# A change to a kernel

A Trainium2 kernel in raw Bass. Each change is traced through the code before it is run; then its result is given, and at the end why.

## The inputs

From the reference program:

~~~python
D_MODEL = 1024
BATCH = 1
SEQ = 128
DEPTH = 2
DEC_BATCH = 1
DEC_SEQ = 512
PAST_LEN = 128
GRID_W = 64
H_A = 4
DK_A = 128
DV_A = 128
CONV_K = 3
CHUNK = 64
H_B = 4
DQK_B = 64
DV_B = 2 * DQK_B
H_C = 8
NOPE_C = 128
ROPE_C = 64
V_C = 128
Q_LORA = 384
KV_LORA = 256
D_FF = 2816
N_EXPERTS = 8
TOP_K = 2
D_FF_EXPERT = 1408
ROPE_BASE = 10000.0
Q_BLOCK = 128
EPS = 1e-6
EVEN_IN_SIZES = (H_A * DK_A, H_A * DK_A, H_A * DV_A, H_A * DV_A, H_A, H_A, H_A, H_A,
                 H_B * 2 * DQK_B, H_B * 2 * DQK_B, H_B * DV_B)
EVEN_IN = sum(EVEN_IN_SIZES)
ODD_IN = Q_LORA + KV_LORA + ROPE_C
kernel_name = 'hybrid_deltanet_diffattn_mla_dit_step'
f32 = jnp.float32
~~~

The reference program's inputs, by name, type and shape:

~~~text
x_prompt: float32 [1, 128, 1024]
x_sample: float32 [1, 512, 1024]
state_delta: float32 [1, 1, 2, 4, 128, 128]
cache_diff_k: float32 [1, 1, 4, 128, 128]
cache_diff_v: float32 [1, 1, 4, 128, 128]
cache_mla_ckv: float32 [1, 1, 128, 256]
cache_mla_krope: float32 [1, 1, 128, 64]
c: float32 [1, 1024]
c_ctx: float32 [1024]
mod_w: float32 [2, 1024, 6144]
mod_b: float32 [2, 6144]
norm_mix: float32 [2, 1024]
norm_ffn: float32 [2, 1024]
final_norm: float32 [1024]
ev_w_in: float32 [1, 1024, 3600]
ev_conv_w: float32 [1, 3, 1536]
ev_a_log: float32 [1, 2, 4]
ev_dt_bias: float32 [1, 2, 4]
ev_onorm: float32 [1, 128]
ev_lambda: float32 [1, 4, 64]
ev_subln: float32 [1, 128]
ev_w_out: float32 [1, 1024, 1024]
ffn_w_gu: float32 [1, 1024, 5632]
ffn_w_down: float32 [1, 2816, 1024]
od_w_in: float32 [1, 1024, 704]
od_q_norm: float32 [1, 384]
od_kv_norm: float32 [1, 256]
od_w_uq: float32 [1, 384, 1536]
od_w_ukv: float32 [1, 256, 2048]
od_w_out: float32 [1, 1024, 1024]
moe_router: float32 [1, 1024, 8]
moe_w_gu: float32 [1, 8, 1024, 2816]
moe_w_down: float32 [1, 8, 1408, 1024]
~~~

## The kernel

This version passes the check below. Parts that the changes do not touch are left out, as marked.

~~~python
from contextlib import ExitStack
import numpy as np
import concourse.bass as bass
from concourse import mybir
ALU = mybir.AluOpType
ACT = mybir.ActivationFunctionType
AX = mybir.AxisListType
F32 = mybir.dt.float32
U32 = mybir.dt.uint32
I32 = mybir.dt.int32
F32R = mybir.dt.float32r
P = 128
D = 1024
KD = D // P
# ... lines 15 to 17 left out
T = SEQ + DEC_SEQ
NT = T // P
HT = T // 2
# ... lines 21 to 24 left out
ROPE = 64
FC = 2816 // P
NE = 8
EC = 1408 // P
WS = 5
WB = 2048
# ... lines 31 to 47 left out
assert C_ROT - C_NEG == WB
# ... lines 49 to 51 left out
class Ring:
    def __init__(self, slots):
        self.slots, self.used, self.stages = slots, [0] * slots, {}
    def plan(self, stage, each, turns=1):
# ... lines 56 to 58 left out
    def use(self, stage, j, turn=0):
        before, per, _, _ = self.stages[stage]
        s = j % self.slots
        return s, turn * per[s] + before[s] + j // self.slots
class Steps:
    def __init__(self, eng, sem):
        self.eng, self.sem, self.n, self.off = eng, sem, 0, 0
    def did(self, ins):
        ins.then_inc(self.sem, 1)
        self.n += 1
    def sync(self):
        self.eng.wait_ge(self.sem, self.n + self.off)
# ... lines 71 to 96 left out
def program(nc, I, O):
    with ExitStack() as ctx:
        def sb(name, shape, dt=F32):
            return ctx.enter_context(nc.sbuf_tensor(name, shape, dt))
        def sem(name):
            return ctx.enter_context(nc.semaphore(name))
        with ExitStack() as plain:
            cst = plain.enter_context(nc.sbuf_tensor("cst", [P, CST], F32))
            wring = plain.enter_context(nc.sbuf_tensor("wring", [P, WS, WB], F32))
            hT = plain.enter_context(nc.sbuf_tensor("hT", [P, KD, T], F32))
# ... lines 107 to 109 left out
        wring_x = sb("wring_x", [P, WS, WB], F32R)
        hT_x, tmp_x = sb("hT_x", [P, KD * T], F32R), sb("tmp_x", [P, KD * T], F32R)
        arena_x = sb("arena_x", [P, 25600 - 1024], F32R)
        wslot = [wring[:, s, :] for s in range(WS)] + [cst[:, C_NEG:C_ROT]]
        wslot_x = [wring_x[:, s, :] for s in range(WS)] + [cst_x[:, C_NEG:C_ROT]]
# ... lines 115 to 137 left out
        def pair(slot, n=HT):
            return ps[:, slot, :].rearrange("p (b n) -> p b n", b=2)[:, :, 0:n]
# ... lines 140 to 147 left out
        def exact(base, *shape):
            names = "abc"[:len(shape)]
            return arena_x[:, base:base + int(np.prod(shape))].rearrange(
                f"p ({' '.join(names)}) -> p {' '.join(names)}", **dict(zip(names, shape)))
# ... lines 152 to 168 left out
        Sst = [hT[:, :, :].rearrange("p k t -> p (k t)")[:, i * 1024:(i + 1) * 1024] for i in range(2)]
# ... lines 170 to 176 left out
        mrow = hT[:, 3, P:T]
        fh = [v.rearrange("p (k t) -> p k t", k=KD) for v in (tmp_x[:, :], hT_x[:, :])]
        actT = chunks(0, FC, T)
        hhi, hlo = exact(0, NT, D), exact(5120, NT, D)
        whi = [exact(10240, 3, WB)[:, s, :] for s in range(3)] + [exact(0, 3, WB)[:, s, :] for s in range(3)]
        ahi, alo = exact(16384, EC, IT), exact(19200, EC, IT)
        sel = exact(22016, NT, IT)
        hrow = [tmp[:, t * D:(t + 1) * D] for t in range(4)] + [arena[:, 23296:24320]]
        yrow = [tmp[:, h * 1024:(h + 1) * 1024].rearrange("p (m n) -> p m n", m=2) for h in range(2)]
        xt = tmp[:, 2048:4096].rearrange("p (m c) -> p m c", m=2)
        yg = chunks(0, 2 * NT, D)
        xg = hT_x[:, 0:4096].rearrange("p (q r n) -> p q r n", q=4, r=2)
        act_x = exact(0, FC, T)
        act_lead = ([fh[i][:, k, :] for i in range(2) for k in range(KD)] + [exact(21504, 4, T)[:, k, :] for k in range(4)]
                    + [exact(FC * T, 2, T)[:, k, :] for k in range(2)])
# ... lines 192 to 197 stand in the diff
        pC = tmp[:, 0:2 * T].rearrange("p (b t) -> p b t", b=2)
        aC = tmp[:, 2 * T:4 * T].rearrange("p (b t) -> p b t", b=2)
        qraw = tmp[:, 4 * T:6 * T].rearrange("p (b t) -> p b t", b=2)
        g_, beta, gcum, glast, eg, ed, el = (dsm[:, i, :, :, :] for i in range(7))
        w_full = [sem(f"w_full{s}") for s in range(WS + 1)]
        ps_full = [sem(f"ps_full{s}") for s in range(4)]
        ps_free = [sem(f"ps_free{s}") for s in range(4)]
        end_full = [sem(f"end_full{s}") for s in range(4)]
        end_free = [sem(f"end_free{s}") for s in range(4)]
        act_step = sem("act_step")
        dve_step = sem("dve_step")
        consts_in, x_in, caches_in, mla_caches_in, state_in = (
            sem(n) for n in ("consts_in", "x_in", "caches_in", "mla_caches_in", "state_in"))
        csilu_ready, crow_ready, lam_ready, modA_ready = (
            sem(n) for n in ("csilu_ready", "crow_ready", "lam_ready", "modA_ready"))
        sq_ready, hs_ready, h_ready = (sem(n) for n in ("sq_ready", "hs_ready", "h_ready"))
        conv_ready, qkv_ready, cn_sq, cn_out = (sem(n) for n in ("conv_ready", "qkv_ready", "cn_sq", "cn_out"))
        gate_in, gate_e, gate_l, g_ready = (sem(n) for n in ("gate_in", "gate_e", "gate_l", "g_ready"))
        decay_in, decay_out = sem("decay_in"), sem("decay_out")
        x_init, eb_ready, diag_ready, xt_ready, pool_step = (
            sem(n) for n in ("x_init", "eb_ready", "diag_ready", "xt_ready", "pool_step"))
        z_out, z_in, x_ready, x_out, xc_in = ([sem(f"{n}{d}") for d in range(2)]
                                              for n in ("z_out", "z_in", "x_ready", "x_out", "xc_in"))
        cm_ready = [sem(f"cm_ready{lv}") for lv in (5, 6)]
        mx_ready, a_ready = sem("mx_ready"), sem("a_ready")
        gb_ready, e_in, e_out, c_ready, dt_ready = (
            sem(n) for n in ("gb_ready", "e_in", "e_out", "c_ready", "dt_ready"))
        s_zero, r_ready, vd_ready = sem("s_zero"), sem("r_ready"), sem("vd_ready")
        os_ready, od_ready, on_ready = sem("os_ready"), sem("od_ready"), sem("on_ready")
        top_ready, top_exp = sem("top_ready"), sem("top_exp")
        hhi_ready, oh_ready, items_ready, sel_ready, silu_ready = (
            sem(n) for n in ("hhi_ready", "oh_ready", "items_ready", "sel_ready", "silu_ready"))
        hrow_ready, slot_ready, rows_dma, y_rows_out, rows_back, x_rows_in, xhi_ready, w_used = (
            sem(n) for n in ("hrow_ready", "slot_ready", "rows_dma", "y_rows_out", "rows_back", "x_rows_in", "xhi_ready", "w_used"))
        yg_in = [sem(f"yg_in{t}") for t in range(NT)]
        ya_ready, yc_ready, fsq_ready, out_ready = (
# ... lines 234 to 239 stand in the diff
        kv_out, state_out, mla_out, y_out = (sem(n) for n in ("kv_out", "state_out", "mla_out", "y_out"))
        astep = Steps(nc.scalar, act_step)
        R = Ring(4)
        plan_b, plan_c = attention_plan(H, 2), attention_plan(HC, 1)
        rope_order = [("P", 0)] + [x for c in range(1, 8) for x in (("P", c), ("R", c - 1))] + [("R", 7)]
        uq_order = [("P", 0)] + [x for c in range(1, 4) for x in (("P", c), ("R", c - 1))] + [("R", 3)]
# ... lines 246 to 265 left out
        for stage, each, turns in (
                ("lam", 2, 1), ("mod", 4, MOD_FIRST // 2), ("norm0", 1, 1), ("qkv", 12, 1), ("z", 4, 1), ("gat", 1, 1),
# ... lines 268 to 278 left out
        def slot_use(stage, j, turn=0):
            if stage in R_end.stages:
                return *R_end.use(stage, j, turn), end_full, end_free
            return *R.use(stage, j, turn), ps_full, ps_free
        def filled(last, stage, j, turn=0):
            s, _, written, _ = slot_use(stage, j, turn)
            last.then_inc(written[s], 1)
        def freed(last, stage, j, turn=0):
            s, _, _, free = slot_use(stage, j, turn)
            last.then_inc(free[s], 1)
        def take(stage, j, turn=0):
            s, n, _, free = slot_use(stage, j, turn)
            if not (isinstance(n, int) and n == 0):
                nc.tensor.wait_ge(free[s], n)
            return s
        def full(eng, stage, j, turn=0):
            s, n, written, _ = slot_use(stage, j, turn)
            eng.wait_ge(written[s], n + 1)
            return s
        def done(eng, stage, j, turn=0):
            s, n, _, free = slot_use(stage, j, turn)
            eng.wait_ge(free[s], n + 1)
        loads = {
            "mod": (I["w_mod"][0:MOD_FIRST], WB, 2, MOD_FIRST // 2, lambda j: ("mod", j)),
            "qkv": (I["w_ev"][0:6], WB, 6, 1, lambda j: ("qkv", 2 * j + 1)),
            "z": (I["w_ev"][6:8], WB, 2, 1, lambda j: ("z", 2 * j + 1)),
            "gat": (I["w_evg"], KD * 16, 1, 1, lambda j: ("gat", 0)),
            "qk": (I["w_ev"][8:12], WB, 4, 1, lambda j: ("qk", rope_order.index(("P", 2 * j + 1)))),
            "vb": (I["w_ev"][12:14], WB, 2, 1, lambda j: ("vb", NT - 1)),
            "mod2": (I["w_mod"][MOD_FIRST:MODS], WB, MODS - MOD_FIRST, 1,
                     lambda j: ("tri", TRI.index(("mA", j))) if j < MOD_SCAN else
                     ("scan", STEP.index(("mA", j))) if j < MOD_END else ("omod", OMOD.index(("mA", j)))),
            "eo": (I["w_eo"], WB, 2, 2, lambda j: ("eo", 2 * j + 1)),
            "fgu": (I["w_gu"], WB, FC, 1, lambda j: ("fgu", 2 * j + 1)),
            "fdn": (I["w_dn"], LK * P, 4, 4, lambda j: ("fdn", j // 2)),
            "oi": (I["w_oi"], WB, 3, 1, lambda j: ("oi", 2 * j + 1)),
            "uqn": (I["w_uq"][0:2], 1536, 2, 1, lambda j: ("uqn", 4 * j + 3)),
            "uqr": (I["w_uq"][2:3], 1536, 1, 1, lambda j: ("uqr", uq_order.index(("P", 3)))),
            "kn": (I["w_ukv"][0:1], WB, 1, 1, lambda j: ("kn", HC - 1)),
            "vv": (I["w_ukv"][1:2], WB, 1, 1, lambda j: ("vv", NT)),
            "oo": (I["w_oo"], WB, 2, 2, lambda j: ("oo", 2 * j + 1)),
            "rt": (I["w_rt"], 64, 1, 1, lambda j: ("rt", 0)),
            "moe": (None, WB, EC + 6, ITEMS, None),
# ... lines 322 to 324 left out
        place = {what: i for i, what in enumerate(order)}
        def wuse(stage, j, turn=0):
            if stage != "moe":
                i = place[stage, j, turn]
                return i % WS, i // WS
            s = j % (WS + 1)
            before = (len(order) - s + WS - 1) // WS if s < WS else 0
            per = (EC + 6 - s + WS) // (WS + 1)
            return s, turn * per + before + j // (WS + 1)
        def block(stage, j, turn=0):
            s, n = wuse(stage, j, turn)
            nc.tensor.wait_ge(w_full[s], 16 * (n + 1))
            return wring[:, s, :]
        def load(sync, stage, j, turn=0, expert=0):
            dram, size, each, _, _ = loads[stage]
            s, n = wuse(stage, j, turn)
# ... lines 341 to 355 left out
            sync.dma_start(wslot[s][:, 0:size], src.rearrange("a p n -> p (a n)")).then_inc(w_full[s], 16)
# ... lines 357 to 395 left out
        def load_moe(sync, j, turn, expert):
            s, n = wuse("moe", j, turn)
# ... lines 398 to 406 left out
            if j < EC:
                src, size = I["w_mgu"][bass.ds(expert * EC + j, 1), :, :], WB
            else:
                half, part = (j - EC) // 3, (j - EC) % 3
                size = wsize(j)
                src = I["w_mdn"][bass.ds(expert * 2 + half, 1), :, part * WB:part * WB + size]
            sync.dma_start(wslot[s][:, 0:size], src.rearrange("a p n -> p (a n)")).then_inc(w_full[s], 16)
# ... lines 414 to 437 left out
        def store_y(sync, half, turn):
            done(sync, "moe", ITEM.index(f"dn{half}"), turn)
            sync.dma_start(
                rows_dram[bass.ds(turn * IT, IT), half * 512:(half + 1) * 512].rearrange("(m p) c -> p m c", p=P),
                yrow[half]).then_inc(y_rows_out, 16)
        def expert_of(sync, item):
            return sync.value_load(item_expert[0:1, bass.ds(item, 1)], min_val=0, max_val=NE - 1)
        def mm(out, lhsT, rhs, first, last):
            return nc.tensor.matmul(out, lhsT, rhs, start=first, stop=last)
        def pe_linear(stage, j, turn, weights, source, n=HT, h_base=None):
            s = take(stage, j, turn)
            out = pair(s, n)
            nk = len(weights)
            for half in range(2):
                for k in range(nk):
                    if half == 0 and h_base is not None:
                        nc.tensor.wait_ge(h_ready, h_base + k + 1)
                    last = mm(out[:, half, :], weights[k], source(k, half * n, half * n + n), k == 0, k == nk - 1)
            last.then_inc(ps_full[s], 1)
            return s
        def pe_first(stage, chunks_, h_base):
            weights, slots = [cols(block(stage, c // 2), KD, 256, c % 2) for c in range(chunks_)], []
            for k in range(KD):
                nc.tensor.wait_ge(h_ready, h_base + k + 1)
                for c in range(chunks_):
                    if k == 0:
                        slots.append(take(stage, c))
                    for half in range(2):
                        last = mm(pair(slots[c])[:, half, :], weights[c][k], from_h(k, half * HT, half * HT + HT),
# ... lines 467 to 469 left out
        def from_h(k, a, b):
            return hT[:, k, a:b]
        def cols(w, nk, width, c):
            return [w[:, k * width + c * P:k * width + (c + 1) * P] for k in range(nk)]
        def pe_lam():
            nc.tensor.wait_ge(consts_in, 16 * 4)
            nc.tensor.wait_ge(lam_ready, 1)
            for i in range(2):
                s = take("lam", i)
                mm(ps[:, s, 0:1], cst[0:64, C_ONE:C_ONE + P], lam_pr[:, i:i + 1], True, True).then_inc(ps_full[s], 1)
        def pe_mod_rows(w, s):
            for r in range(2):
                for g in range(4):
                    k = 4 * r + g
                    last = mm(ps[32 * g:32 * g + 32, s, 0:256], crow[:, k * 32:(k + 1) * 32],
                              w[:, k * 256:(k + 1) * 256], r == 0, r == 1)
            return last
        def pe_mod_cols(buf, s):
            for j in range(2):
                last = mm(ps[:, s, 2 * j:2 * j + 2], mrow[:, buf * 256 + j * P:buf * 256 + (j + 1) * P],
# ... lines 490 to 496 left out
        def pe_mod():
            nc.tensor.wait_ge(crow_ready, 1)
            for i in range(MOD_FIRST // 2):
                for j in range(2):
                    w, s = block("mod", j, i), take("mod", j, i)
                    filled(pe_mod_rows(w, s), "mod", j, i)
                for j in range(2):
                    done(nc.tensor, "mod", j, i)
                    s = take("mod", 2 + j, i)
                    filled(pe_mod_cols(j, s), "mod", 2 + j, i)
# ... lines 507 to 529 left out
        def act_norm(act, n, x_done, meanwhile=lambda: None):
# ... lines 531 to 535 left out
            astep.then(nc.scalar.activation(rstd[:, :].rearrange("p (b n) -> p b n", b=2), pair(s), ACT.Ln,
                                            bias=eps, scale=1.0 / D))
            freed(nc.scalar.activation(rstd[:, :], rstd[:, :], ACT.Exp, scale=-0.5), f"norm{n}", 0)
            if n < 4:
                m = (0, 3, 6, 9)[n]
                act.wait_ge(modA_ready, n + 1)
                for k in range(KD):
                    act.wait_ge(hs_ready, 8 * n + k + 1)
                    if n == 1:
                        for a, b, c in SEGS:
                            nc.scalar.activation(fh[0][:, k, a:b], hT[:, k, a:b], ACT.Identity,
                                                 bias=modcol[:, m * 16 + 2 * k + c:m * 16 + 2 * k + c + 1])
                    for a, b, c in SEGS:
                        last = nc.scalar.activation(hT[:, k, a:b], hT[:, k, a:b], ACT.Identity,
                                                    bias=modcol[:, m * 16 + 2 * k + c:m * 16 + 2 * k + c + 1])
                    last.then_inc(h_ready, 1)
        def pe_norm(n):
            s = take(f"norm{n}", 0)
            for k in range(KD):
                nc.tensor.wait_ge(sq_ready, 8 * n + k + 1)
                for half in range(2):
                    last = nc.tensor.matmul(pair(s)[:, half, :], ones, tc[:, k, half * HT:(half + 1) * HT],
                                            start=(k == 0), stop=(k == KD - 1))
            filled(last, f"norm{n}", 0)
        def dve_norm(dve, st, n):
# ... lines 561 to 563 left out
            for k in range(KD):
                for a, b, c in (SEGS if n < 4 else ((0, T, 0),)):
                    A = modA[:, n, k, c:c + 1] if n < 4 else wsm[:, S_NORM + 32 + k:S_NORM + 33 + k]
                    last = nc.vector.scalar_tensor_tensor(hT[:, k, a:b], xc[:, k, a:b], A, rstd[:, a:b],
# ... lines 568 to 575 left out
        def act_colnorm(act, stage, groups, base, scale, squared=False):
# ... lines 577 to 579 left out
            for four in range(0, len(groups), 4):
                gs = range(four, min(four + 4, len(groups)))
                for g in gs:
                    s = full(act, stage, g)
                    last = nc.scalar.activation(tc[:, first[g], :].rearrange("p (b n) -> p b n", b=2), pair(s), ACT.Ln,
# ... lines 585 to 587 left out
                for g in gs:
                    s, _ = R.use(stage, g)
                    nc.scalar.activation(tc[:, first[g], :], tc[:, first[g], :], ACT.Exp, scale=-0.5
                                         ).then_inc(ps_free[s], 1)
        def pe_colnorm(stage, groups, base):
            i = 0
            for g, group in enumerate(groups):
                s = take(stage, g)
                nc.tensor.wait_ge(cn_sq, base + i + len(group))
                for half in range(2):
                    for c in range(len(group)):
                        last = mm(pair(s)[:, half, :], ones, tc[:, i + c, half * HT:(half + 1) * HT],
# ... lines 600 to 602 left out
        def dve_colnorm(dve, st, stage, groups):
            i = 0
            for g, group in enumerate(groups):
                done(dve, stage, g)
                for src, dst, w in group:
                    last = nc.vector.scalar_tensor_tensor(dst, src, w, tc[:, i, :], ALU.mult, ALU.mult)
                last.then_inc(cn_out, 1)
                i += len(group)
        l2_groups = [[(qkvT[:, c, :], qkvT[:, c, :], P ** -0.5 if c < H else 1.0)] for c in range(8)]
        obn_groups = [[(hT[:, H + h, :], hT[:, H + h, :], wsm[:, S_SUBLN:S_SUBLN + 1])] for h in range(H)]
        mla_groups = [[(cq[:, c, :], cq[:, c, :], wsm[:, S_QN + c:S_QN + c + 1]) for c in range(3)],
# ... lines 614 to 627 stand in the diff
                    last = mm(ps[:, s, t * 16:(t + 1) * 16], hT[:, k, t * P:(t + 1) * P], w[:, k * 16:(k + 1) * 16],
                              k == 0, k == KD - 1)
            last.then_inc(ps_full[s], 1)
            for j, (what, c) in enumerate(rope_order):
                if what == "P":
                    if c % 2 == 0:
                        w = block("qk", c // 2)
                    pe_linear("qk", j, 0, cols(w, KD, 256, c % 2), from_h)
                else:
                    done(nc.tensor, "qk", rope_order.index(("P", c)))
                    s = take("qk", j)
                    mm(ps[:, s, 0:DEC_SEQ], rot, qkraw[:, c % 2, SEQ:T], True, True).then_inc(ps_full[s], 1)
            pe_colnorm("l2", l2_groups, 0)
            w = [block("vb", 0), block("vb", 1)]
            for t in range(NT):
                s = take("vb", t)
                for b in range(2):
                    for k in range(KD):
# ... lines 646 to 653 stand in the diff
                nc.scalar.activation(raw[:, 2 + HT:2 + T], ps[:, s, 512:512 + HT], ACT.Copy).then_inc(ps_free[s], 1)
                act.wait_ge(conv_ready, c + 1)
                nc.scalar.activation(qkvT[:, c, 0:SEQ], cv[:, 0:SEQ], ACT.Silu)
                nc.scalar.activation(qkvT[:, c, SEQ:T], cv[:, SEQ + 1:T + 1], ACT.Silu).then_inc(qkv_ready, 1)
            for c in range(4):
                s = full(act, "z", c)
                nc.scalar.activation(zT[:, c, :].rearrange("p (b n) -> p b n", b=2), pair(s), ACT.Silu
# ... lines 661 to 673 left out
            for c in range(8):
                j = rope_order.index(("P", c))
                if c >= 2:
                    done(act, "qk", rope_order.index(("R", c - 2)))
                s = full(act, "qk", j)
                nc.scalar.activation(qkraw[:, c % 2, :].rearrange("p (b n) -> p b n", b=2), pair(s), ACT.Copy,
                                     scale=64 ** -0.5 if c < H else 1.0).then_inc(ps_free[s], 1)
        def dve_rope(st, raw_in, dst, s, prompt=True):
            nc.vector.tensor_copy(dst[:, 0:SEQ], raw_in[:, 0:SEQ])
            nc.vector.tensor_tensor(dst[:, SEQ:T], raw_in[:, SEQ:T], cos, ALU.mult)
# ... lines 684 to 690 stand in the diff
                cw = wsm[:, S_CONV + 3 * c:S_CONV + 3 * c + 3]
                st.then(nc.vector.tensor_scalar(cv, raw[:, 0:641], cw[:, 0:1], None, ALU.mult))
                st.then(nc.vector.scalar_tensor_tensor(cv, raw[:, 1:642], cw[:, 1:2], cv, ALU.mult, ALU.add))
                nc.vector.scalar_tensor_tensor(cv, raw[:, 2:643], cw[:, 2:3], cv, ALU.mult, ALU.add
                                               ).then_inc(conv_ready, 1)
            s = full(dve, "gat", 0)
            nc.vector.tensor_copy(gates_sb[:, :], ps[:, s, 0:80]).then_inc(ps_free[s], 1)
# ... lines 698 to 726 left out
        def attention(heads, streams, stage, order, scores, values, probs, turned, item_base, stat):
            items = attention_items(heads)
            at = {x: j for j, x in enumerate(order)}
# ... lines 730 to 732 left out
            def pe():
                for j, (what, i, st_) in enumerate(order):
                    h, t = items[i]
                    blocks = (0,) if t == 0 else tuple(range(1, NT + 1))
                    if what == "scores":
                        s = take(stage, j)
                        if t == 0:
                            terms = scores(h, t, st_, 0, P)
                            for n, (q, k) in enumerate(terms):
                                last = mm(ps[:, s, 0:P], q, k, n == 0, n == len(terms) - 1)
                        else:
                            for half in range(2):
                                terms = scores(h, t, st_, P + half * HT, P + (half + 1) * HT)
                                for n, (q, k) in enumerate(terms):
                                    last = mm(pair(s)[:, half, :], q, k, n == 0, n == len(terms) - 1)
# ... lines 748 to 753 left out
                    else:
                        done(nc.tensor, stage, at[("turn", i, 0)])
                        s = take(stage, j)
                        for n, b in enumerate(blocks):
                            last = mm(ps[:, s, 0:P], values(h, b), turned(i)[:, n * P:(n + 1) * P],
                                      n == 0, n == len(blocks) - 1)
                    last.then_inc(ps_full[s], 1)
            def view(i, ap, s):
                if items[i][1] == 0:
                    return ps[:, s, 0:P], ap[:, 0:P]
                return pair(s), ap.rearrange("p (b n) -> p b n", b=2)
            def dve(eng, st):
                for i in range(len(items) + 2):
# ... lines 767 to 788 left out
                    if i >= 2:
                        h, t = items[i - 2]
                        s = full(eng, stage, at[("values", i - 2, 0)])
                        nc.vector.tensor_copy(hT[:, stat + h, t * P:(t + 1) * P], ps[:, s, 0:P]
                                              ).then_inc(ps_free[s], 1)
            def act(eng):
                for i in range(len(items) + 1):
                    if i < len(items):
                        for st_ in range(streams):
                            eng.wait_ge(mx_ready, (item_base * 2 if streams == 1 else 0) + i * streams + st_ + 1)
                            s, _ = R.use(stage, at[("scores", i, st_)])
# ... lines 800 to 802 left out
                    if i >= 1:
                        s = full(eng, stage, at[("turn", i - 1, 0)])
                        w = P if items[i - 1][1] == 0 else T
                        nc.scalar.activation(turned(i - 1)[:, 0:w], ps[:, s, 0:w], ACT.Copy).then_inc(ps_free[s], 1)
# ... lines 807 to 829 left out
        def pool_delta(pool):
# ... lines 831 to 864 left out
            for t in range(NT):
                for n, lv in enumerate((5, 6)):
# ... lines 867 to 874 left out
        def substitute(eng, st, d):
            order = "p (r c) -> p r c" if d else "p (c r) -> p r c"
            L, X = (ap.rearrange(order, r=B32) for ap in (zin[d], xin[d]))
            for k in range(B32 - 1):
# ... lines 879 to 882 left out
                last = eng.tensor_tensor(X[:, k + 1:B32, 0:n], X[:, k + 1:B32, 0:n], part, ALU.subtract)
# ... lines 884 to 887 left out
        def pe_delta():
# ... lines 889 to 891 left out
            for d in range(2):
                mm(ps[:, s, d * 20:d * 20 + 20], tri[d], g_[:, d, :, :].rearrange("p t h -> p (t h)"), True, True)
            mm(ps[:, s, 40:80], ones, g_.rearrange("p d t h -> p (d t h)"), True, True).then_inc(ps_full[s], 1)
            def decay_rows(t):
                nc.tensor.wait_ge(gb_ready, t + 1)
                s = take("tri", prod("grow", t))
                for i in range(2 * H):
                    last = mm(ps[:, s, i * P:(i + 1) * P], gb[:, i * P:(i + 1) * P], tri[i // H], True, True)
                last.then_inc(ps_full[s], 1)
            decay_rows(0)
            for t in range(NT):
# ... lines 903 to 912 left out
                for h in range(H):
                    mm(ps[:, s, h * P:(h + 1) * P], qkvT[:, H + h, a:b], qkvT[:, H + h, a:b], True, True)
                for h in range(H):
                    last = mm(ps[:, s, 512 + h * P:512 + (h + 1) * P], qkvT[:, H + h, a:b], qkvT[:, h, a:b], True, True)
# ... lines 917 to 927 left out
            for t in range(NT):
                XT = XTs[t % 2]
                done(nc.tensor, "tri", prod("turn", t))
                for n, lv in enumerate((5, 6)):
                    for d in range(2):
# ... lines 933 to 936 left out
                        for out, r in zip(bank(s), heads_of(d)):
                            last = mm(out, dC[n][:, r], dD[:, r], True, True)
# ... lines 939 to 941 left out
                    for d in range(2):
# ... lines 943 to 946 left out
                        for out, r in zip(bank(s), heads_of(d)):
                            last = mm(out, dT1[:, r], XT[:, r], True, True)
                        last.then_inc(ps_full[s], 1)
                        if lv == 5:
                            s = take("tri", prod("X", t, 5, d))
                            for out, r in zip(bank(s), heads_of(d)):
                                last = mm(out, XT[:, r], dT1[:, r], True, True)
# ... lines 954 to 961 left out
        def pe_mod_a(stage, j, b):
            if b == 0:
                nc.tensor.wait_ge(crow_ready, 2)
            w, s = block("mod2", b), take(stage, j)
# ... lines 966 to 979 left out
        def act_delta(act):
# ... lines 981 to 990 left out
            for t in range(NT):
                s = full(act, "tri", prod("tok", t))
                nc.scalar.activation(tok[:, t, :], ps[:, s, :], ACT.Copy).then_inc(ps_free[s], 1)
# ... lines 994 to 1018 left out
        def act_turned(act, t):
            s = full(act, "tri", prod("turn", t))
            nc.scalar.activation(dD, ps[:, s, :], ACT.Copy).then_inc(ps_free[s], 1)
        def dve_delta(dve, st):
# ... lines 1023 to 1026 left out
            nc.vector.tensor_tensor(ed, glast, gcum, ALU.subtract).then_inc(decay_in, 1)
# ... lines 1028 to 1067 left out
            for t in range(NT):
                XT = XTs[t % 2]
                for d in range(2):
# ... lines 1071 to 1074 left out
                    nc.vector.tensor_tensor(dD[:, c], dD[:, c], ps[:, s, 0:512], ALU.subtract).then_inc(ps_free[s], 1)
                    dve.wait_ge(xt_ready, 2 * t + d + 1)
                    nc.vector.tensor_tensor(XT[:, c], XT[:, c], ps[:, sx, 0:512], ALU.subtract).then_inc(ps_free[sx], 1)
                if t + 1 < NT:
                    widen(dve, t + 1)
                for d in range(2):
# ... lines 1081 to 1083 left out
                    nc.vector.tensor_tensor(DTs[:, t, c], XT[:, c], ps[:, sx, 0:512], ALU.subtract).then_inc(ps_free[sx], 1)
# ... lines 1085 to 1240 left out
        def pe_ffn():
            slots = []
            nc.tensor.wait_ge(fhi_ready, 2)
            for k in range(KD + 2):
                for n, kk, ready in ((0, k, (h_ready, 8 + k + 1)), (1, k - 2, (hlo_ready, k - 1))):
                    if not 0 <= kk < KD:
                        continue
                    nc.tensor.wait_ge(*ready)
# ... lines 1249 to 1291 left out
        def act_fhi(act, j):
            s, n = wuse("fgu", j)
            act.wait_ge(w_full[s], 16 * (n + 1))
            if j >= 3:
                full(act, "fgu", 2 * (j - 3) + 1)
            nc.scalar.activation(fhi[:, j % 3, :], wring[:, s, :], ACT.Copy).then_inc(fhi_ready, 1)
        def dve_flo(dve, j):
            dve.wait_ge(fhi_ready, j + 1)
            s = wuse("fgu", j)[0]
            nc.vector.tensor_tensor(wring_x[:, s, :], wring[:, s, :], fhi[:, j % 3, :].bitcast(F32), ALU.subtract).then_inc(flo_ready, 1)
# ... lines 1302 to 1305 left out
        def act_early_lead(act, k):
            done(act, "fgu", 2 * k + 1)
            nc.scalar.activation(act_lead[k], actT[:, k, :], ACT.Copy).then_inc(lead_ready, 1)
        def act_lead_parts(act):
# ... lines 1310 to 1313 left out
            for k in LEADS[4:]:
                nc.scalar.activation(act_lead[k], actT[:, k, :], ACT.Copy).then_inc(lead_ready, 1)
        def write_left(eng, ks, ready):
            for k in ks:
                eng.wait_ge(lead_ready, LEADS.index(k) + 1)
                eng.tensor_tensor(act_x[:, k, :], actT[:, k, :], act_lead[k].bitcast(F32), ALU.subtract
                                  ).then_inc(ready, 1)
        def act_dhi(act, b, turn):
            s, n = wuse("fdn", b, turn)
            act.wait_ge(w_full[s], 16 * (n + 1))
            if turn:
                full(act, "fdn", b // 2, turn - 1)
            nc.scalar.activation(dhi[:, b, :], wslot[s][:, 0:LK * P], ACT.Copy).then_inc(dhi_ready, 1)
        def dve_dlo(dve, b, turn):
            dve.wait_ge(dhi_ready, turn * 4 + dplace(b, turn))
            s = wuse("fdn", b, turn)[0]
            nc.vector.tensor_tensor(wslot_x[s][:, 0:LK * P], wslot[s][:, 0:LK * P], dhi[:, b, :].bitcast(F32),
                                    ALU.subtract).then_inc(dlo_ready, 1)
# ... lines 1332 to 1351 left out
        def pool_hlo(pool):
            for k in range(KD):
                pool.wait_ge(h_ready, 8 + k + 1)
# ... lines 1355 to 1368 left out
        def pe_odd_in():
# ... lines 1370 to 1376 left out
            mm(ps[:, s, 0:DEC_SEQ], rot, krraw[:, SEQ:T], True, True).then_inc(ps_full[s], 1)
        def pe_odd_qkv():
# ... lines 1379 to 1386 left out
            for j, (what, c) in enumerate(uq_order):
                if what == "P":
                    pe_linear("uqr", j, 0, cols(w, 3, 512, c), from_cq)
                else:
                    done(nc.tensor, "uqr", uq_order.index(("P", c)))
                    s = take("uqr", j)
                    mm(ps[:, s, 0:DEC_SEQ], rot, qraw[:, c % 2, SEQ:T], True, True).then_inc(ps_full[s], 1)
# ... lines 1394 to 1460 left out
        def pe_router():
            nc.tensor.wait_ge(h_ready, 32)
# ... lines 1463 to 1481 left out
        def dve_router(dve, st):
# ... lines 1483 to 1492 left out
            nc.vector.tensor_tensor(tw, top[:, :, 1], top[:, :, 0], ALU.subtract).then_inc(top_ready, 1)
# ... lines 1494 to 1548 left out
        def act_whi(act, b, i):
            s, n = wuse("moe", b, i)
            act.wait_ge(w_full[s], 16 * (n + 1))
# ... lines 1552 to 1559 left out
            nc.scalar.activation(whi[b % 6][:, 0:wsize(b)], wslot[s][:, 0:wsize(b)], ACT.Copy).then_inc(whi_ready, 1)
        def write_wlo(eng, b, i, ready):
            eng.wait_ge(whi_ready, i * (EC + 6) + (b + 1))
            s, size = wuse("moe", b, i)[0], wsize(b)
            eng.tensor_tensor(wslot_x[s][:, 0:size], wslot[s][:, 0:size], whi[b % 6][:, 0:size].bitcast(F32), ALU.subtract
                              ).then_inc(ready, 1)
# ... lines 1566 to 1586 left out
        def act_gathered(act, stage, j, q, turn):
            s = full(act, stage, j, turn)
            nc.scalar.activation(xg[:, q, :, :].rearrange("p r n -> p (r n)"), ps[:, s, :], ACT.Copy
                                 ).then_inc(ps_free[s], 1)
        def pe_item(i, tiles):
# ... lines 1592 to 1599 left out
            for j in range(EC):
                w, s = pe_whi(j, i), take("moe", at(f"gu{j}"), i)
                for m in range(tiles):
                    for k in range(KD):
                        for part in range(2):
                            mm(ps[:, s, m * 512:m * 512 + 256], xpart(part, k)[:, m * P:(m + 1) * P],
                               w[:, k * 256:(k + 1) * 256], k + part == 0, False)
                w = pe_wlo(j, i)
                for m in range(tiles):
                    for k in range(KD):
                        last = mm(ps[:, s, m * 512:m * 512 + 256], xpart(0, k)[:, m * P:(m + 1) * P],
# ... lines 1611 to 1615 left out
            for half in range(2):
                if half == 1:
                    pe_turn_x(i)
                s = take("moe", at(f"dn{half}"), i)
                for b in range(3):
                    blk, ks = EC + 3 * half + b, range(4 * b, min(4 * b + 4, EC))
                    if half == 0:
                        done(nc.tensor, "moe", at(f"tr{ks[-1]}"), i)
                    w = pe_whi(blk, i)
                    for k in ks:
                        for m in range(tiles):
                            for a in (ahi, alo):
                                mm(ps[:, s, m * 512:(m + 1) * 512], a[:, k, m * P:(m + 1) * P],
                                   w[:, (k % 4) * 512:(k % 4 + 1) * 512], k == 0 and a is ahi, False)
                    w = pe_wlo(blk, i)
                    for k in ks:
                        for m in range(tiles):
                            last = mm(ps[:, s, m * 512:(m + 1) * 512], ahi[:, k, m * P:(m + 1) * P],
                                      w[:, (k % 4) * 512:(k % 4 + 1) * 512], False, k == EC - 1)
                    if half == 0 and b == 0:
                        turned(EC - 1)
                    if half == 1 and b < 2:
# ... lines 1638 to 1662 left out
        def act_moe(act):
            at = ITEM.index
            act.wait_ge(mla_out, 32)
            for t in range(NT):
                s = full(act, "ht", t)
                nc.scalar.activation(hhi[:, t, :], ps[:, s, :], ACT.Copy).then_inc(hhi_ready, 1)
# ... lines 1669 to 1674 left out
            with act.Fori(0, ITEMS) as i:
                with act.If(i < n):
                    for j in range(EC):
# ... lines 1678 to 1682 left out
                        nc.scalar.activation(sgE[:, j % 2, :, :], pair(s, P), ACT.Silu).then_inc(silu_ready, 1)
# ... lines 1684 to 1697 left out
        def act_xhi(act, q, i):
            s = full(act, "moe", ITEM.index(f"xt{q}"), i)
            nc.scalar.activation(xg[:, q, 0, :], ps[:, s, 0:2 * IT], ACT.Copy).then_inc(xhi_ready, 1)
        def dve_xlo(dve, q, i):
            dve.wait_ge(xhi_ready, i * 4 + (q + 1))
            s, _ = R.use("moe", ITEM.index(f"xt{q}"), i)
            nc.vector.tensor_tensor(xg[:, q, 1, :], ps[:, s, 0:2 * IT], xg[:, q, 0, :].bitcast(F32), ALU.subtract
                                    ).then_inc(ps_free[s], 1)
        def act_ahi(act, j, i):
            s = full(act, "moe", ITEM.index(f"tr{j}"), i)
            nc.scalar.activation(ahi[:, j, :], ps[:, s, 0:IT], ACT.Copy).then_inc(ahi_ready, 1)
        def dve_alo(dve, j, i):
            dve.wait_ge(ahi_ready, i * EC + (j + 1))
            s, _ = R.use("moe", ITEM.index(f"tr{j}"), i)
            nc.vector.tensor_tensor(alo[:, j, :], ps[:, s, 0:IT], ahi[:, j, :].bitcast(F32), ALU.subtract
# ... lines 1713 to 1726 left out
        def pool_moe(pool):
# ... lines 1728 to 1733 left out
            nc.gpsimd.tensor_tensor(att[:, 12:13], eps, eps, ALU.subtract).then_inc(rows_back, 1)
# ... lines 1735 to 1740 left out
        def dve_y(dve, half, i):
            s = full(dve, "moe", ITEM.index(f"dn{half}"), i)
            dve.wait_ge(rows_dma, 16 * 2 * NT)
            dve.wait_ge(y_rows_out, i * 32 + 16)
            nc.vector.tensor_copy(yrow[half], ps[:, s, :].rearrange("p (m n) -> p m n", m=2)).then_inc(ps_free[s], 1)
        def dve_moe(dve):
            at = ITEM.index
            n = items_of(dve)
            with dve.Fori(0, ITEMS) as i:
                with dve.If(i < n):
                    for j in range(EC):
# ... lines 1752 to 1758 left out
                        s, _ = R.use("moe", at(f"gu{j}"), i)
# ... lines 1760 to 1777 left out
        def act_fin(act):
            at = FIN.index
            def weigh(t):
                act.wait_ge(yg_in[t], 32)
                nc.scalar.activation(yg[:, 2 * t, :], yg[:, 2 * t, :], ACT.Copy, scale=tokw[:, 0, t:t + 1]
# ... lines 1783 to 1796 left out
        def pe_fin():
            for what in FIN:
# ... lines 1799 to 1803 left out
                else:
                    nc.tensor.wait_ge(fsq_ready, t + 1)
                    for k in range(KD):
                        last = mm(ps[:, s, 0:P], ones, fsq[t % 2][:, k, :], k == 0, k == KD - 1)
                filled(last, "fin", FIN.index(what))
        def dve_fin(dve):
# ... lines 1810 to 1814 left out
            def scale_out(t):
                done(dve, "fin", at(f"fn{t}"))
                for k in range(KD):
                    last = nc.vector.scalar_tensor_tensor(hT[:, k, tile(t)], xc[:, k, tile(t)],
# ... lines 1819 to 1838 left out
        def sync_fin(sync):
            y = O["y"].rearrange("p (k t) -> p k t", k=KD)
            for t in range(NT):
                sync.wait_ge(out_ready, t + 1)
                sync.dma_start(y[:, :, tile(t)], hT[:, :, tile(t)]).then_inc(y_out, 16)
# ... lines 1844 to 1846 left out
        def _(sync):
# ... lines 1848 to 1852 left out
                if stage == "moe":
                    load_items(sync)
                else:
                    load_stage(sync, stage)
                if stage == "mod":
                    sync.dma_start(xT[:, :], I["x"]).then_inc(x_in, 16)
# ... lines 1859 to 1864 stand in the diff
            pool.dma_start(O["dk"], kT[:, :, 0:SEQ]).then_inc(kv_out, 16)
            done(pool, "vb", 0)
            pool.dma_start(O["dv"], vB[:, 0, :]).then_inc(kv_out, 16)
            pool_delta(pool)
            done(pool, "scan", step(0, 4))
            pool.dma_start(O["state"], Sst[0]).then_inc(state_out, 16)
# ... lines 1871 to 1918 left out
        def _(dve):
# ... lines 1920 to 1930 left out
            st.then(nc.vector.tensor_tensor(neglam[:, :], lam_e[:, 1:2], lam_e[:, 0:1], ALU.subtract))
# ... lines 1932 to 1990 left out
def kernel(**inputs):
# ... lines 1992 to 2006 left out
    before = (i[:, None] <= i[None, :]).astype(_np.float64)
# ... lines 2008 to 2023 left out
    half = ROPE // 2
    inv = (_np.float32(10000.0) ** (-_np.arange(0, half, 2, dtype=_np.float32) / _np.float32(half))).astype(_np.float32)
# ... lines 2026 to 2072 left out
    I = {n[3:]: nc.dram_tensor(n, a.shape, F32, kind="ExternalInput").ap() for n, a in arrays.items()}
# ... lines 2074 to 2085 left out
~~~

## The check

Each version is built for the chip and then run in the instruction-level simulator with its race detector on. The run must end, and the outputs must be finite and agree with the reference within bounds. A version can fail by a data race, a semaphore race, a deadlock, NaN or inf, wrong values, a read of memory that it has not written, or a refusal by the build. The simulator fills memory that was never written with NaN and refuses most reads of bytes that still belong to an earlier tile.

## Change 1, to the kernel above

~~~diff
--- before.py
+++ after.py
@@ -192,6 +192,8 @@
         dhi = exact((FC + 2) * T, 4, LK * P)
         sg = arena[:, FC * T:(FC + 2) * T].rearrange("p (b t) -> p b t", b=2)
         fhi = exact((FC + 2) * T, 3, WB)
+        h_hi, h_lo = fh[0], exact(10240, KD, T)
+        ehi = [exact(15872, 3, WB)[:, s, :] for s in range(3)]
         qn, qr, kn, vC = chunks(0, HC, T), chunks(5120, 4, T), chunks(7680, HC, TK), chunks(13824, NT + 1, 1024)
         krT, ckv, cq = arena[:, 19968:19968 + TK], chunks(20736, 2, TK), chunks(22272, 3, T)
         krraw = arena[:, 24192:24192 + T]
@@ -234,6 +236,8 @@
             sem(n) for n in ("ya_ready", "yc_ready", "fsq_ready", "out_ready"))
         dhi_ready, dlo_ready, lead_ready, left_ready, left_pool_ready = (
             sem(n) for n in ("dhi_ready", "dlo_ready", "lead_ready", "left_ready", "left_pool_ready"))
+        ex_hi_ready, ex_lo_ready, ehi_ready, elo_ready = (
+            sem(n) for n in ("ex_hi_ready", "ex_lo_ready", "ehi_ready", "elo_ready"))
         hlo_ready, fhi_ready, flo_ready = sem("hlo_ready"), sem("fhi_ready"), sem("flo_ready")
         ahi_ready = sem("ahi_ready")
         whi_ready, wlo_ready, wlo_pool_ready = sem("whi_ready"), sem("wlo_ready"), sem("wlo_pool_ready")
@@ -614,14 +618,21 @@
                       [(ckv[:, c, 0:T], ckv[:, c, 0:T], wsm[:, S_KVN + c:S_KVN + c + 1]) for c in range(2)]]
         def pe_even_in():
             pe_first("qkv", 4, 0)
-            for c in range(4, 12):
-                if c % 2 == 0:
-                    w = block("qkv", c // 2)
-                pe_linear("qkv", c, 0, cols(w, KD, 256, c % 2), from_h)
-            for c in range(4):
-                if c % 2 == 0:
-                    w = block("z", c // 2)
-                pe_linear("z", c, 0, cols(w, KD, 256, c % 2), from_h)
+            for n in range(2, EX):
+                for u in range(2):
+                    stage, c = ex_chunk(n, u)
+                    s = take(stage, c)
+                    for prod, (w, h, ready) in enumerate(((ehi[n % 3], h_hi, ehi_ready), (ehi[n % 3], h_lo, ehi_ready),
+                                                          (wring_x[:, ex_slot(n), :], h_hi, elo_ready))):
+                        if u == 0:
+                            nc.tensor.wait_ge(ready, n - 1)
+                        for k in range(KD):
+                            if n == 2 and u == 0 and prod < 2:
+                                nc.tensor.wait_ge(ex_lo_ready if prod else ex_hi_ready, k + 1)
+                            for half in range(2):
+                                last = mm(pair(s)[:, half, :], w[:, k * 256 + u * P:k * 256 + (u + 1) * P],
+                                          h[:, k, half * HT:(half + 1) * HT], prod + k == 0, prod == 2 and k == KD - 1)
+                    filled(last, stage, c)
             w, s = block("gat", 0), take("gat", 0)
             for t in range(NT):
                 for k in range(KD):
@@ -646,8 +657,35 @@
                         last = mm(ps[:, s, b * 256:(b + 1) * 256], hT[:, k, t * P:(t + 1) * P],
                                   w[b][:, k * 256:(k + 1) * 256], k == 0, k == KD - 1)
                 last.then_inc(ps_full[s], 1)
+        EX = 8
+        def ex_chunk(n, u):
+            return ("qkv", 2 * n + u) if n < 6 else ("z", 2 * (n - 6) + u)
+        def ex_slot(n):
+            return wuse("qkv", n)[0] if n < 6 else wuse("z", n - 6)[0]
+        def act_ehi(act, n):
+            s, use = wuse("qkv", n) if n < 6 else wuse("z", n - 6)
+            act.wait_ge(w_full[s], 16 * (use + 1))
+            if n >= 5:
+                full(act, *ex_chunk(n - 3, 1))
+            nc.scalar.activation(ehi[n % 3], wring[:, s, :], ACT.Copy).then_inc(ehi_ready, 1)
+        def dve_elo(dve, n):
+            dve.wait_ge(ehi_ready, n - 1)
+            s = ex_slot(n)
+            nc.vector.tensor_tensor(wring_x[:, s, :], wring[:, s, :], ehi[n % 3].bitcast(F32), ALU.subtract
+                                    ).then_inc(elo_ready, 1)
+        def pool_ex_lo(pool):
+            for k in range(KD):
+                pool.wait_ge(ex_hi_ready, k + 1)
+                nc.gpsimd.tensor_tensor(h_lo[:, k, :], hT[:, k, :], h_hi[:, k, :].bitcast(F32), ALU.subtract
+                                        ).then_inc(ex_lo_ready, 1)
         def act_even_in(act):
+            for k in range(KD):
+                nc.scalar.activation(h_hi[:, k, :], hT[:, k, :], ACT.Copy).then_inc(ex_hi_ready, 1)
+            act_ehi(act, 2)
+            act_ehi(act, 3)
             for c in range(12):
+                if c % 2 == 0 and 4 <= c // 2 + 3 < EX:
+                    act_ehi(act, c // 2 + 3)
                 s = full(act, "qkv", c)
                 nc.scalar.activation(raw[:, 1:1 + SEQ], ps[:, s, 0:SEQ], ACT.Copy)
                 nc.scalar.activation(raw[:, 2 + SEQ:2 + HT], ps[:, s, SEQ:HT], ACT.Copy)
@@ -684,7 +722,11 @@
             st.then(nc.vector.tensor_tensor(rtmp, ps[:, s, 0:DEC_SEQ], sin, ALU.mult))
             nc.vector.tensor_tensor(dst[:, SEQ:T], dst[:, SEQ:T], rtmp, ALU.add).then_inc(ps_free[s], 1)
         def dve_even_in(dve, st):
+            dve_elo(dve, 2)
+            dve_elo(dve, 3)
             for c in range(12):
+                if c % 2 == 0 and 4 <= c // 2 + 3 < EX:
+                    dve_elo(dve, c // 2 + 3)
                 done(dve, "qkv", c)
                 if c:
                     dve.wait_ge(qkv_ready, c)
@@ -1859,6 +1901,8 @@
             sync_fin(sync)
         @block_.gpsimd
         def _(pool):
+            pool_ex_lo(pool)
+            full(pool, "z", 3)
             pool.dma_start(kT[:, :, T:TK], I["ck"]).then_inc(caches_in, 16)
             pool.dma_start(vB[:, NT, :], I["cv"]).then_inc(caches_in, 16)
             done(pool, "qk", 15)
~~~

### Trace

1. Hunks in order.
- Hunk 1: `h_hi` is `fh[0]`, all of `tmp_x` (8×640 = 5120 columns). `h_lo` is arena 10240..15360. `ehi` is three blocks of 2048 at arena 15872..22016.
- Hunk 2: four new semaphores.
- Hunk 3: PE weight blocks 2..7 (qkv 4..11, z 0..3) become three F32R products.
- Hunk 4: helpers `act_ehi`, `dve_elo`, `pool_ex_lo`. ACT makes `h_hi` and `ehi` before and within its qkv loop.
- Hunk 5: DVE makes the weight remainders.
- Hunk 6: Pool makes `h_lo`, then waits for z 3 before the cache DMAs.

2. Bounds and operands. `arena_x` has 25600 − 1024 = 24576 columns, and the highest new column is 22016. No memory is allocated. `h_hi`, `h_lo`, `ehi` and `wring_x` are all F32R SBUF. Pool touches only SBUF. Each half of `pair(s)` is at most 320 columns in its own bank of 512, so each accumulation group has a bank to itself. Both operands of every new product are F32R, as in the existing split products.

3. Flags of one group. For each half, start is `prod + k == 0`, true once at product 0, k = 0. Stop is at product 2, k = 7. That makes 24 matmuls per half. The sum is hi·hi + hi·lo (weight hi, h lo) + lo·hi. The omitted lo·lo term is second order. The loop name `prod` is local to `pe_even_in`, and no printed line there calls the outer `prod`. `EX` is defined in the enclosing body before the engine blocks call the closures.

4. Weight counts. n = 2 makes `ehi_ready` 1, and DVE and PE both wait for n − 1 = 1. n = 4 gives 3, n = 7 gives 6. `elo_ready` runs the same way. The removed `block()` wait on `w_full` is replaced by ACT's `act.wait_ge(w_full[s], 16 * (use + 1))`, which reaches PE through `ehi_ready` and `elo_ready`. `ehi_ready` is raised only by ACT's activations and `elo_ready` only by DVE's `tensor_tensor`, all compute instructions of one engine, and both only rise, so different increments do not meet one wait.

5. Reuse of `ehi`. Slots for n = 2..7 are 2, 0, 1, 2, 0, 1. At n = 5 slot 2 is rewritten after `full(act, *ex_chunk(2, 1))`, that is qkv 5. PE finished both chunks of block 2 by then, and DVE's read of that slot precedes `elo_ready`, which PE awaited. n = 7 waits for qkv 9, which covers block 4. This closes.

6. Is there a cycle? ACT reaches n = 5 at c = 4, before evacuating chunk 4. It waits for qkv 5, whose PSUM slot needs qkv 1 freed, and that happened at c = 1. qkv 5 needs `elo_ready` 1, made by DVE before its loop. At c = 8, n = 7 waits for qkv 9, needing the slot of qkv 5 (freed) and block 4's remainder (`dve_elo` at c = 2). DVE at c = 8 waits for `ehi_ready` 6, which ACT produces ahead of waiting on `conv_ready` 9. Weight reloads: z 1 reuses the ring slot of qkv block 2, released after qkv 5. No cycle appears.

7. In-place remainder. DVE overwrites `wring_x[:, s, :]` after ACT's read of the same slot, ordered by `ehi_ready`. PE reads it after `elo_ready`. The next load follows the PE chunk named in `loads`, for example `("qkv", 2 * j + 1)`, and that chunk is finished after the remainder product. The chain is complete.

8. Pool's cache DMAs write `kT` and `vB`, which may share arena columns with `h_lo` and `ehi`; their definitions are left out. `full(pool, "z", 3)` comes after the last PE read of both. The rope and value writers follow PE chunks issued after z. `qkvT`, `zT`, `raw` and `cv` have unprinted addresses, so no verdict rests on them.

9. Source of `h_hi`. The activations in `act_norm` write `hT[:, k, a:b]` on ACT, with `last.then_inc(h_ready, 1)`. The new loop on the same ACT queue is:
`nc.scalar.activation(h_hi[:, k, :], hT[:, k, :], ACT.Copy).then_inc(ex_hi_ready, 1)`.
Does anything make ACT wait for its own writes? There is no `act.wait_ge(h_ready, k + 1)` and no `astep.sync()` in the loop. The `hs_ready` waits in `act_norm` concern DVE's earlier write, before the bias. The first `w_full` wait comes after all eight copies and concerns a DMA.

10. Is queue order enough? ScalarE issues in strict FIFO, yet the Trainium skill's VectorE page warns that same-engine read-after-write is not safe without a semaphore, and reports a stale ScalarE case too (an accumulator output used as the next op's `scale`). That case is not this distance: `h_hi[:, 0]` reads a chunk written a full loop earlier, and each k has other activations between. So silicon might well return the right values here, but no completion wait exists for the race detector. This kernel guards such pairs elsewhere: `astep.then` sits between the Ln and Exp on `rstd`, and `st.then` between the `cv` steps. At n = 1, `fh[0]` is computed from the pre-bias `hT`, ahead of the in-place write, so there it needs no wait of this kind.

11. Could an unseen line close it? ACT's block body is left out. The old `act_even_in` began with `full(act, "qkv", 0)`, which covers PE's reads of all `hT` chunks, but it now stands after the copies. The old code thus needed no extra `h_ready` wait at the call.

12. Pool. `pool_ex_lo` waits for `ex_hi_ready` k + 1 and reads `hT`, also ACT's data. It inherits the order through ACT's copy. `pool_hlo`, by contrast, has `pool.wait_ge(h_ready, 8 + k + 1)`.

13. Weighing. Arithmetic, counts, slots and deadlock check out. The unordered ACT write and ACT read of `hT` is on every schedule and comes first, in the very first new instruction. The remaining doubt is an unseen wait in ACT's block. The forecast is a data race on `hT` between the norm's bias activations and the `h_hi` copies.

Verdict before the run: it fails with a data race (chance of passing: 27 in 100).

### Result

The version failed with a data race.

~~~text
RaceCondition: Single-core race (core 0)
READ(hT) without proper synchronization with prior op WRITE(hT) which is Activation instruction #14, but this READ is only synchronized with Activation instructions through #13.
Prior Instruction I-1118 : ACT Activation wait:S[hs_ready]>=1 out=[dt.float32@hT_set:[[5120, 128], [1, 128]]] in=[dt.float32@hT_set:[[5120, 128], [1, 128]], dt.float32@modcol_set:[[192, 128], [1, 1]], 1, 0] func=ActivationFunctionType.Identity 
Current Instruction I-1141 : ACT Activation out=[dt.float32r@tmp_x_set:[[5120, 128], [1, 640]]] in=[dt.float32@hT_set:[[5120, 128], [1, 640]], 0, 1, 0] func=ActivationFunctionType.Copy  update:S[ex_hi_ready]++1
~~~

## Trying a fix

Step 9 found this fault. I-1118, which waits for `hs_ready` 1, is the 128-column bias write of `hT` chunk 0. I-1141 is the 640-column copy to `h_hi`. Each copy needs its chunk's `h_ready` count, k + 1; Pool inherits that order through `ex_hi_ready`.

~~~diff
--- before.py
+++ after.py
@@ -681,4 +681,5 @@
         def act_even_in(act):
             for k in range(KD):
+                act.wait_ge(h_ready, k + 1)
                 nc.scalar.activation(h_hi[:, k, :], hT[:, k, :], ACT.Copy).then_inc(ex_hi_ready, 1)
             act_ehi(act, 2)
~~~

At n = 0 `act_norm` raises `h_ready` once per chunk, after its last segment, so k + 1 covers every write of chunk k. Those increments stand earlier in ACT's queue, so no cycle arises. Pool and PE follow the copies by semaphores. The remaining risk is a second fault hidden so far: `tmp_x` and the arena ranges may overlap buffers such as `raw` or `cv`, whose definitions are left out. Chance of passing: 70 in 100.

The patched version passed the check.

The run bears out the cause and shows no second fault, so no fault came from the overlap feared for `tmp_x` and the arena; whether those ranges overlap `raw` or `cv` rests on left-out lines. The patched version was not run on a chip. The patch cures the fault with one wait per chunk. It takes back no part of the change and gives up only the overlap of each copy with the end of its chunk's bias writes.

## Why change 1 failed

The deciding rule comes from the message: issue order between two ScalarE activations does not count as completion. Before the change PE read `hT` behind `h_ready`, and ACT's first act in `act_even_in` was `full(act, "qkv", 0)`, so no ACT read there ran ahead of a completion wait.

For a chip the matter stays open. The VectorE page measured stale same-engine reads between consecutive instructions and found that one intervening DVE op removed them. Here other activations stand between write and read on ScalarE, and no run shown here tells whether a chip would read stale values.

The trace in hindsight. The forecast was right, and step 9 decided it. Step 13 placed the fault at the first new instruction, which the message bears out. Recounted, these hold: 24 matmuls per half, `ehi` slots 2, 0, 1, 2, 0, 1, `ehi_ready` 6 for n = 7, and top column 22016. The result settles the doubt of steps 11 and 13: no unseen wait covered the bias write. Steps 6 and 8 rested partly on left-out lines, the load order and the addresses of `kT`, `vB` and `qkvT`; the passing run raises nothing against them. Step 12's Pool read is ordered through `ex_hi_ready`, with or without ACT's new wait.

To carry over. When a new instruction reads what its own engine wrote earlier, look for a completion wait that covers that write, above all where the instruction is put ahead of the wait that the engine's code used to begin with. In this run the race detector did not accept ScalarE queue order in its place.
